# A change to a kernel

A Trainium2 kernel in raw Bass. Each change is traced through the code before it is run; then its result is given, and at the end why.

## The inputs

From the reference program:

~~~python
D_MODEL = 1024
BATCH = 1
SEQ = 2048
DEPTH = 1
CONV_WIDTH = D_MODEL // 2
CONV_KERNEL = 31
SSM_WIDTH = D_MODEL // 2
SSM_GROUP = 16
SSM_GROUPS = SSM_WIDTH // SSM_GROUP
SSM_STATE = 64
FFN_HIDDEN = ((8 * D_MODEL + 3 * 256 - 1) // (3 * 256)) * 256
IN_COLS = 2 * CONV_WIDTH + SSM_WIDTH + 2 * D_MODEL
N_MOD = 6
EPS = 1e-6
DT_MIN = 1e-3
DT_MAX = 1e-1
kernel_name = "hybrid_conv_s5_gated_block"
_drawn_inputs = setup_inputs
def setup_inputs(seed: int = 0) -> dict:
    key = jax.random.key(seed)
    ks = jax.random.split(key, 32)
    f32 = jnp.float32
    L, D, G, P, H = DEPTH, D_MODEL, SSM_GROUPS, SSM_STATE, SSM_GROUP
    def nrm(k, shape, fan_in):
        return jax.random.normal(k, shape, f32) * fan_in ** -0.5
    def gain(k, shape):
        return 1.0 + 0.05 * jax.random.normal(k, shape, f32)
    n_idx = jnp.arange(P, dtype=f32)
    a_re = -0.5 + 0.01 * jax.random.normal(ks[8], (L, G, P), f32)
    a_im = math.pi * n_idx[None, None, :] + 0.01 * jax.random.normal(ks[9], (L, G, P), f32)
    log_dt = jax.random.uniform(ks[10], (L, G), f32, math.log(DT_MIN), math.log(DT_MAX))
    return {
        "x": jax.random.normal(ks[0], (BATCH, SEQ, D), f32),
        "c": jax.random.normal(ks[1], (BATCH, D), f32),
        "w_ada": nrm(ks[2], (L, D, N_MOD * D), D) * 0.5,
        "b_ada": 0.02 * jax.random.normal(ks[3], (L, N_MOD * D), f32),
        "norm1_g": gain(ks[4], (L, D)),
        "w_in": nrm(ks[5], (L, D, IN_COLS), D),
        "conv_w": nrm(ks[6], (L, CONV_KERNEL, CONV_WIDTH), CONV_KERNEL),
        "conv_b": 0.02 * jax.random.normal(ks[7], (L, CONV_WIDTH), f32),
        "conv_ln_g": gain(ks[11], (L, CONV_WIDTH)),
        "conv_ln_b": 0.02 * jax.random.normal(ks[12], (L, CONV_WIDTH), f32),
        "conv_proj": nrm(ks[13], (L, CONV_WIDTH, D), CONV_WIDTH),
        "ssm_a_re": a_re,
        "ssm_a_im": a_im,
        "ssm_b_re": nrm(ks[14], (L, G, P, H), 2 * H),
        "ssm_b_im": nrm(ks[15], (L, G, P, H), 2 * H),
        "ssm_c_re": nrm(ks[16], (L, G, H, P), P),
        "ssm_c_im": nrm(ks[17], (L, G, H, P), P),
        "ssm_d": jax.random.normal(ks[18], (L, SSM_WIDTH), f32),
        "ssm_log_dt": log_dt,
        "ssm_glu": nrm(ks[19], (L, SSM_WIDTH, 2 * D), SSM_WIDTH),
        "w_out": nrm(ks[20], (L, D, D), D),
        "norm2_g": gain(ks[21], (L, D)),
        "w_ffn_in": nrm(ks[22], (L, D, 2 * FFN_HIDDEN), D),
        "w_ffn_out": nrm(ks[23], (L, FFN_HIDDEN, D), FFN_HIDDEN),
        "final_g": gain(ks[24], (D,)),
    }
def setup_inputs(seed=0):
    import zlib
    import numpy as np
    out = dict(_drawn_inputs(seed))
    spreads = {}
    factors = {'b_ada': 3.234,
     'norm1_g': 8.0,
     'conv_b': 8.0,
     'conv_ln_g': 8.0,
     'conv_ln_b': 25.82,
     'ssm_a_re': 64.0,
     'ssm_a_im': 64.0,
     'ssm_b_re': 64.0,
     'ssm_b_im': 64.0,
     'ssm_c_re': 64.0,
     'ssm_c_im': 64.0,
     'ssm_log_dt': 64.0,
     'norm2_g': 3.82}
    for name, (base, spread) in spreads.items():
        noise = np.random.default_rng([zlib.crc32(name.encode()), seed]).standard_normal(out[name].shape)
        drawn = base * np.exp(spread * noise) if base else spread * noise
        out[name] = __import__('jax').numpy.asarray(drawn.astype(out[name].dtype))
    for name, factor in factors.items():
        out[name] = (out[name] * factor).astype(out[name].dtype)
    return out
~~~

## The kernel

This version passes the check below. Parts that the changes do not touch are left out, as marked.

~~~python
from contextlib import ExitStack
import numpy as np
import concourse.bass as bass
from concourse import mybir
ALU = mybir.AluOpType
ACT = mybir.ActivationFunctionType
F32 = mybir.dt.float32
F32R = mybir.dt.float32r
BF16 = mybir.dt.bfloat16
I32 = mybir.dt.int32
P = 128
EPS = 1e-6
class Steps:
    def __init__(self, sem, phases):
        self.sem, self.at, self.base, self.per, self.names = sem, {}, {}, {}, {}
        total = 0
        for phase, times, segments in phases:
            n = 0
            names = []
            for seg, rep in segments:
                for j, name in enumerate(seg):
                    assert (phase, name) not in self.at, name
# ... lines 23 to 28 left out
    def step(self, phase, name):
        want = self.names[phase][self.next[phase]]
        assert want == name, f"{phase}: {name} where {want} stands"
        self.next[phase] += 1
        return self.sem, 1
    def again(self, phase):
        self.finished()
        self.next[phase] = 0
    def after(self, phase, b, name, it=0):
        at, width = self.at[phase, name]
        return self.sem, self.base[phase] + at + b * self.per[phase] + it * width
    def before(self, phase, b, name, it=0):
        at, width = self.at[phase, name]
        round_ = self.per[phase] if it is None else width
        v = self.base[phase] + at - round_
        assert v >= 0, (phase, name, v)
        return self.sem, v + b * self.per[phase] + (0 if it is None else it * width)
    def start(self, phase, b):
        return self.sem, self.base[phase] + b * self.per[phase]
    def finished(self):
        for phase, n in self.next.items():
            assert n in (0, len(self.names[phase])), (phase, self.names[phase][n])
def build(nc, x, c, w_ada, b_ada, norm1_g, w_in, conv_w, conv_b, conv_ln_g, conv_ln_b, conv_proj,
          ssm_a_re, ssm_a_im, ssm_b_re, ssm_b_im, ssm_c_re, ssm_c_im, ssm_d, ssm_log_dt, ssm_glu,
          w_out, norm2_g, w_ffn_in, w_ffn_out, final_g, out):
    SEQ, D = x.shape[1], x.shape[2]
    TAPS, CW = conv_w.shape[1], conv_w.shape[2]
    G, NST, HG = ssm_b_re.shape[1:]
    FF = w_ffn_out.shape[1]
    SW = G * HG
    TB = 512
    NB = SEQ // TB
    TT = TB // P
    KD = D // P
    KC = CW // P
    KS = SW // P
    KF = FF // P
    T = P // HG
    NC = TB // T
    GQ = 512 // NC
    NQ = G // GQ
    GT = P // HG
    HALO = TAPS - 1
    CH = 1024
    HALF = D // 2
    ADA = 3
    SLABS = [("pe", k, h, r) for k in range(5) for h in range(2) for r in range(2)]
# ... lines 76 to 78 left out
    first_gate = last_slab(1) + 1
    RAW, SPL = 3, 2
# ... lines 81 to 83 left out
    MIX_CHUNKS = [("in", o_ssm + m * P) for m in range(KS)]
# ... lines 85 to 91 left out
    NMIX = len(MIX_CHUNKS)
    FI = KF // 2
    NFFN = 2 * KF + 2 * (KF // 2)
    assert NMIX % (RAW * SPL) == 0 and NFFN % (RAW * SPL) == 0
    x2_d = nc.dram_tensor("x2_scratch", (SEQ, D), F32).ap()
    us_d = nc.dram_tensor("us_scratch", (SW, T, NC), F32).ap()
    ys_d = nc.dram_tensor("ys_scratch", (SW, T, NC), F32).ap()
    wt_d = nc.dram_tensor("wt_scratch", (P, G, P), F32).ap()
    vk_d = nc.dram_tensor("vk_scratch", (P, G, 2, P), F32).ap()
# ... lines 101 to 108 left out
    with ExitStack() as ctx:
        cursor = [(nc.sbuf_base + 63) // 64 * 64]
        def place(name, shape, dtype=F32, at=None):
            size = int(np.prod(shape[1:])) * (2 if dtype == BF16 else 4)
            off = cursor[0] if at is None else at
            t = nc.alloc_sbuf_tensor_at(name, list(shape), dtype, offset=off)
            if at is None:
                cursor[0] = (off + size + 63) // 64 * 64
            return t
# ... lines 118 to 210 left out
        nat_v = place("nat_v", [6 * KD + 3 * KD + 3 * KC, P])
# ... lines 212 to 219 left out
        bg = place("bg", [P, 2, D], at=dt_at)
# ... lines 221 to 226 left out
        bank = [ctx.enter_context(nc.psum_tensor(f"bank{i}", [P, 512], F32)) for i in range(8)]
        Z, Q = [0, 1, 2, 3], [4, 5, 6, 7]
        def sem(name):
            return ctx.enter_context(nc.semaphore(name))
        R = range
        norm_act = ["ns0", "ns1", "ns2", "ns3", "nsd"]
        norm_dve = ["nms", "nr", "nx0", "nx1", "nx2", "nx3"]
        h_steps = [f"h{k}" for k in R(KD)]
        h_act = [n for k in R(KD) for n in (f"hh{k}", f"h{k}")]
        h_dve = [f"hl{k}" for k in R(KD)]
        GL = [0, 2, 4, 7]
# ... lines 238 to 246 left out
            pe_mix += [["ln1"], ["ln2"], [], []][p]
        for p in R(KD // 2):
            pe_mix += [f"h{k}" for k in pair(p)] + [f"cp{m}" for m in pair(p)]
        for f in R(2):
            pe_mix += [f"oc{f}{j}" for j in R(KD // 2 - 1)] + [f"o{f}{i}" for i in R(TT)]
        pe_loop = ["fg0", "fu0", "fg1", "fu1"]
        pe_out = []
        for f in R(2):
            for j in R(KF // 2 - 1):
                pe_out += [f"fc{f}_{j}"] + ([f"h{j - 1}"] if f == 0 and 1 <= j <= KD else [])
            pe_out += [f"p{f}{i}" for i in R(TT)]
        ada_steps = lambda lo, hi: [f"ada{n}" for n in R(lo, hi) if SLABS[n][0] == "pe"]
        pe_pro = ["v0"] + ada_steps(0, ADA) + ["v1", "v2"] + ada_steps(ADA, first_gate) + ["mt", "ct0", "ct1"] + h_steps
        pe_pro += ada_steps(first_gate, last_slab(3) + 1) + [f"wt{n}" for n in R(8)]
        pe_pro += ada_steps(last_slab(3) + 1, len(SLABS)) + ["mt2", "sg0", "sg1"]
        pe_pro += [f"kk{n}" for n in R(8)]
        tensor = Steps(sem("tensor_done"), [
            ("pro", 1, [(pe_pro, 1)]), ("mix", NB, [(pe_mix, 1)]),
            ("ffn", NB, [(pe_loop, FI), (pe_out, 1)])])
        act_mix = [f"us{m}" for m in R(KS)] + [f"ug{m}" for m in R(KC)] + [f"S{q}" for q in R(NQ)]
        act_mix += gl(0, GL[3])
        for q in R(NQ):
            act_mix += [f"Y{q}", f"gl{GL[3] + q}"]
        act_mix += gl(GL[3] + NQ, 2 * KD - 2) + [f"{a}{m}" for m in R(KS) for a in ("gh", "ge")]
        act_mix += gl(2 * KD - 2, 2 * KD)
# ... lines 272 to 277 left out
        scal = Steps(sem("scalar_done"), [
            ("pro", 1, [(act_pro, 1)]), ("mix", NB, [(act_mix, 1)]), ("ffn", NB, [(act_out, 1)])])
        silu = Steps(sem("silu_done"), [("start", 1, [(["a", "b"], 1)]), ("ffn", NB, [(act_loop, FI)])])
        CUT = [[0, 13, 15, TAPS, TAPS], [0, 13, 15, TAPS, TAPS], [0, 12, 14, TAPS, TAPS], [0, 3, 6, TAPS, TAPS]]
        def conv_steps(part, tiles):
            longest = max(CUT[m][part + 1] - CUT[m][part] for m in tiles)
            return [(CUT[m][part] + n, m) for n in R(longest) for m in tiles if CUT[m][part] + n < CUT[m][part + 1]]
# ... lines 285 to 313 left out
        def is_z(n):
            return n[0] in "uzh" or n[:2] in ("gl", "cp") or n[:2] in ("fg", "fu")
# ... lines 316 to 330 left out
        def reader(phase, n):
            if n in pe_loop:
                return (silu, "fs" + n[2]) if n[:2] == "fg" else (hidden, "fm" + n[2])
            if n[:2] in ("us", "gl", "zb", "ug") or n[0] in "hSY":
                return scal, n
            if n == "ln2":
                return scal, "lsd"
            return vec, {"ua": "u" + n[2:], "ln": "cen3", "cp": "mc" + n[2:], "za": "ms" + n[2:],
                         "o0": "oa" + n[1:], "o1": "oa" + n[1:], "p0": "pa" + n[1:], "p1": "pa" + n[1:]}[n[:2]]
        order = {"pro": h_steps, "mix": pe_mix, "ffn": pe_loop + pe_out}
        def bank_free(phase, b, n, it=0):
            use = [m for m in order[phase] if plan.get((phase, m)) == plan[phase, n]]
            j = use.index(n)
            if j and not (n in pe_loop):
                who, step = reader(phase, use[j - 1])
                last = FI - 1 if use[j - 1] in pe_loop else 0
                return who.after(phase, b, step, last)
            if n in pe_loop:
                who, step = reader(phase, n)
                return who.before(phase, b, step, it)
            who, step = reader(phase, use[-1])
            return who.before(phase, b, step, None)
# ... lines 353 to 364 left out
        rows_in = sem("rows_in")
        small_in = sem("small_in")
        bg_in = sem("bg_in")
# ... lines 368 to 375 left out
        SMALL_LOADS = 4 + 4 + 1
        mark = {}
# ... lines 378 to 391 left out
        def chunk_used(phase, b, n, it=0):
            return tensor.after(phase, b, chunk_no[phase, n])
        block = ctx.enter_context(nc.Block())
        @block.vector
        def _(dve):
            v = nc.vector
            def link(ins, name=None):
                mark["n"] = mark.get("n", 0) + 1
                ins.then_inc(pro_v, 1)
                dve.wait_ge(pro_v, mark["n"])
                if name:
                    mark[name] = mark["n"]
            dve.wait_ge(consts, 6)
            TWO_PI = 2 * np.pi
            c1_ = float(np.float32(6.28125))
            c2_ = float(np.float32(TWO_PI - 6.28125))
            MAGIC = float(1.5 * 2 ** 23)
            PI_ = float(np.float32(3.1415925))
            def reduce_angle(dst, src, tmp):
                link(v.tensor_scalar(tmp, src, float(1 / TWO_PI), MAGIC, ALU.mult, ALU.add))
                link(v.tensor_scalar(tmp, tmp, MAGIC, None, ALU.subtract))
                link(v.scalar_tensor_tensor(out=dst, in0=tmp, scalar=-c1_, in1=src, op0=ALU.mult, op1=ALU.add))
                link(v.scalar_tensor_tensor(out=dst, in0=tmp, scalar=-c2_, in1=dst, op0=ALU.mult, op1=ALU.add))
                link(v.tensor_scalar(dst, dst, PI_, -PI_, ALU.min, ALU.max))
            def angles(table, tmp, angle, n, name):
                flat = lambda a: a.rearrange("p a b -> p (a b)")
                steps = iota_f[:, 0:n].unsqueeze(2).broadcast_to([P, n, G])
                link(v.tensor_tensor(table[:, 0, :, :], steps, angle.unsqueeze(1).broadcast_to([P, n, G]), ALU.mult))
                reduce_angle(flat(table[:, 0, :, :]), flat(table[:, 0, :, :]), flat(tmp[:, :, :]))
                x_ = flat(table[:, 0, :, :])
                link(v.scalar_tensor_tensor(out=flat(table[:, 1, :, :]), in0=x_, scalar=-1.0, in1=x_,
                                            op0=ALU.mult, op1=ALU.min), name)
            def wait_self(phase, b, name, it=0):
                dve.wait_ge(*vec.after(phase, b, name, it))
            def low(lo, src, hi, phase, step):
                v.tensor_tensor(lo, src, hi.bitcast(F32), ALU.subtract).then_inc(*vec.step(phase, step))
            def norm_scale(phase, b):
                dve.wait_ge(*scal.after(phase, b, "ns3"))
                v.tensor_scalar(ss[:], ss[:], 1.0 / D, EPS, ALU.mult, ALU.add).then_inc(*vec.step(phase, "nms"))
                dve.wait_ge(*scal.after(phase, b, "nsd"))
                v.reciprocal(rs[:], sd[:]).then_inc(*vec.step(phase, "nr"))
                wait_self(phase, b, "nr")
                for i in R(TT):
                    v.tensor_scalar(xs[:, i, :], xs[:, i, :], rs[:, i:i + 1], None, ALU.mult)\
                        .then_inc(*vec.step(phase, f"nx{i}"))
            def h_split(phase, b, k):
                dve.wait_ge(*scal.after(phase, b, f"h{k}"))
                low(h_lo[:, k, :], tr[k % 4][:], h_hi[:, k, :], phase, f"hl{k}")
            def scale_of(which):
                link(v.tensor_scalar(scale[which][:], mod[:, (2 * which + 1) * KD:(2 * which + 2) * KD],
                                     1.0, None, ALU.add))
                link(v.tensor_tensor(scale[which][:], scale[which][:], ng[:, which * KD:(which + 1) * KD],
                                     ALU.mult), f"scale{which}")
            def shift_and_scale(which):
                dve.wait_ge(*tensor.after("pro", 0, f"ada{last_slab((1, 4)[which])}"))
                link(v.tensor_copy(modrow[:], bank[5][0:4, :]), f"modrow{which}")
                dve.wait_ge(*tensor.after("pro", 0, ("mt", "mt2")[which]))
                by_row = lambda a: a.rearrange("p (r j) -> p r j", j=4)
                link(v.tensor_tensor(by_row(mod[:, 2 * which * KD:2 * (which + 1) * KD]),
                                     bank[6][:, 0:16].rearrange("p (j r) -> p r j", j=4),
                                     by_row(bmod[:, 3 * which * KD:(3 * which + 2) * KD]), ALU.add))
                scale_of(which)
            dve.wait_ge(*tensor.after("pro", 0, "v0"))
            nv = 6 * KD + 3 * KD + 3 * KC
            link(v.tensor_copy(vt[:], bank[0][:, 0:nv]), "vt")
            dve.wait_ge(*scal.after("pro", 0, "cs"))
            link(v.tensor_copy(zc[:, :, 3], cact[:]), "zc")
            dve.wait_ge(*tensor.after("pro", 0, "v2"))
            link(v.tensor_copy(sv[:, 0:2, :].rearrange("p a g -> p (a g)"), bank[1][:, 0:2 * G]))
            link(v.tensor_copy(cwt[:].rearrange("p m t -> p (m t)"), bank[2][:, 0:KC * TAPS]))
# ... lines 462 to 482 left out
            link(v.tensor_tensor(den, t0, t1, ALU.add))
            link(v.reciprocal(den, den))
            link(v.tensor_tensor(t0, nr, ar, ALU.mult))
            link(v.tensor_tensor(t1, e_i, ai, ALU.mult))
            link(v.tensor_tensor(qr, t0, t1, ALU.add))
            link(v.tensor_tensor(qr, qr, den, ALU.mult))
            link(v.tensor_tensor(t0, e_i, ar, ALU.mult))
            link(v.tensor_tensor(t1, nr, ai, ALU.mult))
            link(v.tensor_tensor(qi, t0, t1, ALU.subtract))
            link(v.tensor_tensor(qi, qi, den, ALU.mult))
            def by_h(a):
                return a.unsqueeze(2).broadcast_to([P, G, HG])
            dve.wait_ge(small_in, SMALL_LOADS * 16)
            link(v.tensor_tensor(b1[:], bx1[:], by_h(qr), ALU.mult))
            link(v.tensor_tensor(ptmp[:], bx2[:], by_h(qi), ALU.mult))
            link(v.scalar_tensor_tensor(out=flat2(b1), in0=flat2(ptmp), scalar=sign[:, 0:1], in1=flat2(b1),
                                        op0=ALU.mult, op1=ALU.add))
            link(v.tensor_tensor(b2[:], bx2[:], by_h(qr), ALU.mult))
            link(v.tensor_tensor(ptmp[:], bx1[:], by_h(qi), ALU.mult))
            link(v.scalar_tensor_tensor(out=flat2(b2), in0=flat2(b2), scalar=sign[:, 0:1], in1=flat2(ptmp),
                                        op0=ALU.mult, op1=ALU.subtract))
            norm_scale("pro", 0)
            shift_and_scale(0)
            dve.wait_ge(*tensor.after("pro", 0, "ct1"))
            link(v.tensor_scalar(flat2(c1), bank[3][:], nsign[:, 0:1], None, ALU.mult))
            link(v.tensor_scalar(flat2(c2), bank[4][:], -1.0, None, ALU.mult), "cc")
            for s in R(T):
                j = T - 1 - s
                link(v.tensor_tensor(wm[:, :, s, :], b1[:], by_h(jer[:, j, :]), ALU.mult))
                link(v.tensor_tensor(ptmp[:], b2[:], by_h(jei[:, j, :]), ALU.mult))
                link(v.tensor_tensor(wm[:, :, s, :], wm[:, :, s, :], ptmp[:], ALU.add), "wm" if s == T - 1 else None)
            for k in R(KD):
                h_split("pro", 0, k)
            for j in R(T + 1):
                link(v.tensor_tensor(vm[:, :, j, :], c1[:], by_h(jer[:, j, :]), ALU.mult))
                link(v.tensor_tensor(ptmp[:], c2[:], by_h(jei[:, j, :]), ALU.mult))
                link(v.tensor_tensor(vm[:, :, j, :], vm[:, :, j, :], ptmp[:], ALU.add), "vm" if j == T else None)
            dve.wait_ge(bg_in, 32)
            for h in R(2):
                cols = slice(h * HALF, (h + 1) * HALF)
                dve.wait_ge(*tensor.after("pro", 0, f"ada{SLABS.index(('pe', 2, h, 1))}"))
                link(v.tensor_tensor(g1b[:, cols], bank[(4, 7)[h]][:], bg[:, 0, cols], ALU.add), f"g1b{h}")
            shift_and_scale(1)
            for h in R(2):
                cols = slice(h * HALF, (h + 1) * HALF)
                dve.wait_ge(*tensor.after("pro", 0, f"sg{h}"))
                link(v.tensor_tensor(g2b[:, cols], bank[6 + h][:], bg[:, 1, cols], ALU.add), "g2b")
            link(v.tensor_tensor(ddiag[:], ident[0:HG, 0:HG].unsqueeze(1).broadcast_to([HG, G, HG]),
                                 dvec[:].unsqueeze(2).broadcast_to([HG, G, HG]), ALU.mult))
            dve.wait_ge(*scal.after("pro", 0, "kk7"))
            link(v.tensor_tensor(kst[:, :, T - 1, :], kst[:, :, T - 1, :], ddiag[:], ALU.add), "kst")
            def mixers(b):
                def conv(part, tiles=R(KC)):
                    for t, m in conv_steps(part, tiles):
                        src = uc[:, m, t:t + TB]
                        w = cwt[:, m, t:t + 1]
                        if t == 0:
                            wait_self("mix", b, f"u{m}")
                            ins = v.tensor_scalar(yc[:, m, :], src, w, cvec[:, 0, m:m + 1], ALU.mult, ALU.add)
                        else:
                            wait_self("mix", b, f"c{t - 1}_{m}")
                            ins = v.scalar_tensor_tensor(out=yc[:, m, :], in0=src, scalar=w, in1=yc[:, m, :],
                                                         op0=ALU.mult, op1=ALU.add)
                        ins.then_inc(*vec.step("mix", f"c{t}_{m}"))
# ... lines 547 to 551 left out
                def quarter(a, q, lo, hi_):
                    return a[:, q * GQ:(q + 1) * GQ, lo:hi_]
                def table(t, q, lo, hi_):
                    return t[:, lo:hi_, q * GQ:(q + 1) * GQ].rearrange("p k g -> p g k")
                def by_g(a):
                    return a.rearrange("p (g k) -> p g k", g=GQ)
# ... lines 558 to 598 left out
                def gated_ssm(p):
                    for m in pair(p):
                        dve.wait_ge(*scal.after("mix", b, f"zb{m}"))
                        if p:
                            wait_self("mix", b, f"mt{m - 2}")
                        v.tensor_tensor(dt_[m % 2][:], bank[plan["mix", f"za{m}"]][:], tr[m % 2][:], ALU.mult)\
                            .then_inc(*vec.step("mix", f"ms{m}"))
                    for m in pair(p):
                        wait_self("mix", b, f"ms{m}")
                        v.tensor_tensor(sg_s[:, m, :], dt_[m % 2][:], sg_s[:, m, :], ALU.mult)\
                            .then_inc(*vec.step("mix", f"mt{m}"))
                def channel_sum(dst, src, name):
                    for m in R(1, KC):
                        if m > 1:
                            wait_self("mix", b, f"{name}{m - 1}")
                        v.tensor_tensor(dst, dst if m > 1 else src[:, 0, :], src[:, m, :], ALU.add)\
                            .then_inc(*vec.step("mix", f"{name}{m}"))
# ... lines 616 to 636 left out
                for p in R(KD // 2):
                    for k in pair(p):
                        h_split("mix", b, k)
                    for m in pair(p):
                        dve.wait_ge(*tensor.after("mix", b, f"cp{m}"))
                        wait_self("mix", b, f"ml{m - 2}" if p else f"mt{KD - 2 + m}")
                        v.tensor_tensor(dt_[m % 2][:], bank[plan["mix", f"cp{m}"]][:], sg_c[:, m, :], ALU.mult)\
                            .then_inc(*vec.step("mix", f"mc{m}"))
# ... lines 645 to 711 left out
        def _(act):
            s = nc.scalar
            def load_vectors():
                for n, src in enumerate((ssm_a_re[0], ssm_a_im[0])):
                    for half in R(2):
                        yield act.dma_start(nat_a[n * G:(n + 1) * G, half * NST:(half + 1) * NST], src)
                yield act.dma_start(sv[:, 2, :], ssm_log_dt[0].partition_broadcast(P))
                for m in R(KC):
                    yield act.dma_start(nat_w[m * TAPS:(m + 1) * TAPS, :], conv_w[0][:, m * P:(m + 1) * P])
            def load_small():
                for n, (re, im) in enumerate(((ssm_c_re, ssm_c_im), (ssm_c_im, ssm_c_re))):
                    flat = lambda a: a[0].rearrange("g h p -> (g h) p").rearrange("(t q) p -> q t p", q=P)
                    yield act.dma_start(cx[:, n, :, 0:NST], flat(re))
                    yield act.dma_start(cx[:, n, :, NST:], flat(im))
                for half in R(2):
                    rows = slice(half * NST, (half + 1) * NST)
                    for dst, src in ((bx1, (ssm_b_re, ssm_b_im)[half]), (bx2, (ssm_b_im, ssm_b_re)[half])):
                        yield act.dma_start(dst[rows, :, :], src[0].rearrange("g p h -> p g h"))
                with nc.allow_non_contiguous_dma(reason="the skip's diagonal, 512 values"):
                    yield act.dma_start(dvec[:], ssm_d[0].rearrange("(g h) -> h g", h=HG))
            mark["vectors"] = mark["small"] = 0
            for ins in load_vectors():
                ins.then_inc(vectors_in, 16)
                mark["vectors"] += 16
            def load_xs(src, row):
                for i in R(TT):
                    act.dma_start(xs[:, i, :], src[bass.ds(row + i * P, P), :]).then_inc(xs_in, 16)
            def norm_stats(phase, b, n_loads):
                act.wait_ge(xs_in, n_loads)
                for i in R(TT):
                    if i:
                        act.wait_ge(*scal.after(phase, b, f"ns{i - 1}"))
                    s.activation(junk[:], xs[:, i, :], ACT.Square, accum_out=ss[:, i:i + 1])\
                        .then_inc(*scal.step(phase, f"ns{i}"))
                act.wait_ge(*vec.after(phase, b, "nms"))
                s.activation(sd[:], ss[:], ACT.Sqrt).then_inc(*scal.step(phase, "nsd"))
            def h_tile(phase, b, k, slot, which, free):
                act.wait_ge(*tensor.after(phase, b, f"h{k}"))
                if free:
                    act.wait_ge(*free)
                for dst, step in ((h_hi[:, k, :], f"hh{k}"), (tr[slot][:], f"h{k}")):
                    s.activation(dst, bank[plan[phase, f"h{k}"]][:], ACT.Identity, scale=scale[which][:, k:k + 1],
                                 bias=mod[:, 2 * which * KD + k:2 * which * KD + k + 1])\
                        .then_inc(*scal.step(phase, step))
            act.wait_ge(consts, 6)
            act.wait_ge(pro_v, mark["vt"])
            s.activation(cact[:], c_in, ACT.Silu).then_inc(*scal.step("pro", "cs"))
            act.wait_ge(vectors_in, mark["vectors"])
            s.activation(sv[:, 2, :], sv[:, 2, :], ACT.Exp).then_inc(*scal.step("pro", "dt"))
            for ins in load_small():
                ins.then_inc(small_in, 16)
                mark["small"] += 16
            assert mark["small"] == SMALL_LOADS * 16
            load_xs(x_d, 0)
            act.wait_ge(pro_v, mark["jargs"])
            s.activation(jexp[:], jexp[:], ACT.Exp).then_inc(*scal.step("pro", "ej"))
            s.activation(mag_t[:], sv[:, 4, :], ACT.Exp, scale=float(T)).then_inc(*scal.step("pro", "m8"))
            s.activation(jei[:], jarg[:, 0, :, :], ACT.Sin).then_inc(*scal.step("pro", "sj"))
            s.activation(jer[:], jarg[:, 1, :, :], ACT.Sin, bias=half_pi[:, 0:1]).then_inc(*scal.step("pro", "cj"))
            act.wait_ge(pro_v, mark["kargs"])
            s.activation(sin_t[:], karg[:, 0, :, :], ACT.Sin, scale=nsign[:, 0:1]).then_inc(*scal.step("pro", "sk"))
            s.activation(cos_t[:], karg[:, 1, :, :], ACT.Sin, bias=half_pi[:, 0:1]).then_inc(*scal.step("pro", "ck"))
            for n, off in enumerate((2 * D, 5 * D)):
                act.dma_start(bg[:, n, :], b_ada[0][off:off + D].partition_broadcast(P)).then_inc(bg_in, 16)
            norm_stats("pro", 0, 64)
            act.wait_ge(pro_v, mark["scale0"])
            act.wait_ge(*scal.after("pro", 0, "ck"))
            for k in R(KD):
                h_tile("pro", 0, k, k % 4, 0, vec.after("pro", 0, f"hl{k - 4}") if k >= 4 else None)
            for n in R(8):
                act.wait_ge(*tensor.after("pro", 0, f"wt{n}"))
                s.activation(wm[:, 4 * n:4 * n + 4, :, :].rearrange("p g s h -> p (g s h)"), bank[n % 4][:], ACT.Copy)\
                    .then_inc(*scal.step("pro", f"wt{n}"))
            for n in R(8):
                act.wait_ge(*tensor.after("pro", 0, f"kk{n}"))
                s.activation(kst[:, 4 * n:4 * n + 4, T - 1:, :],
                             bank[n % 4][0:HG, :].rearrange("p (g s h) -> p g s h", g=4, s=T), ACT.Copy).then_inc(*scal.step("pro", f"kk{n}"))
            act.wait_ge(*scal.after("pro", 0, "wt7"))
            act.dma_start(wt_d, wm[:].rearrange("p g s h -> p g (s h)")).then_inc(mat_out, 16)
            act.wait_ge(pro_v, mark["vm"])
            act.dma_start(vk_d[:, :, 0, :], vm[:, :, 1:, :].rearrange("p g s h -> p g (s h)")).then_inc(mat_out, 16)
            act.wait_ge(pro_v, mark["kst"])
            act.wait_ge(acc_done, 5)
            for t in R(T):
# ... lines 796 to 798 left out
            def exchange(dst, src, landed):
                for to, half in ((0, 1), (1, 0)):
                    d, s_ = (a[i * NST:(i + 1) * NST] for a, i in ((dst, to), (src, half)))
                    if len(src.shape) == 3:
                        d = d.rearrange("p (g k) -> p g k", g=GQ)
                    act.dma_start(d, s_).then_inc(landed, 16)
            def mixers(b, next_x, row, which):
                act.wait_ge(mat_out, 16 * (2 + T))
                for m in R(KS):
# ... lines 808 to 827 left out
                def gate(i):
                    act.wait_ge(*tensor.after("mix", b, f"gl{i}"))
                    dst = (sg_c if i < KD else sg_s)[:, i % KD, :]
                    s.activation(dst, bank[plan["mix", f"gl{i}"]][:], ACT.Sigmoid).then_inc(*scal.step("mix", f"gl{i}"))
# ... lines 832 to 866 left out
                def gate_b(p):
                    for m in pair(p):
                        act.wait_ge(*tensor.after("mix", b, f"zb{m}"))
                        act.wait_ge(*vec.after("mix", b, f"ms{m - 2}" if p else f"ysl{m}"))
                        s.activation(tr[m % 2][:], bank[plan["mix", f"zb{m}"]][:], ACT.Sigmoid)\
                            .then_inc(*scal.step("mix", f"zb{m}"))
# ... lines 873 to 907 left out
            for i in R(TT):
                act.wait_ge(x2_out[i], 1 + 16 * 2 * NB)
            act.dma_start(fgb[:], final_g.partition_broadcast(P)).then_inc(fg_in, 16)
            with act.Fori(0, NB) as b:
                act.wait_ge(final_out, 1 + 64 * b)
# ... lines 913 to 937 left out
        def _(pe):
            t = nc.tensor
            pe.wait_ge(consts, 6)
            pe.wait_ge(rows_in, 16 * 7)
            def vectors(*which):
                for n in which:
                    src = (nat_v, nat_a, nat_w)[n]
                    rows = src.shape[0]
                    t.transpose(bank[n][:, 0:rows], src[:], ident[0:rows, 0:rows])\
                        .then_inc(*tensor.step("pro", f"v{n}"))
            vectors(0)
            def modulation(lo, hi):
                for n in R(lo, hi):
                    who, kind, half, rows = SLABS[n]
                    if who != "pe":
                        continue
                    pe.wait_ge(ada_in[n % ADA], 16 * (n // ADA + 1))
                    for j in R(KD // 2):
                        k = rows * KD // 2 + j
                        if kind == 2:
                            ins = t.matmul(bank[(4, 7)[half]][:], cbc[:, k, :], ada[n % ADA][:, j, :],
                                           start=(k == 0), stop=(k == KD - 1))
                        else:
                            r = 2 * (kind % 3) + half
                            ins = t.matmul(bank[5][0:4, :], zc[:, k, 3 - r:7 - r], ada[n % ADA][:, j, :],
                                           start=(r == 0 and k == 0), stop=(r == 3 and k == KD - 1))
                    ins.then_inc(*tensor.step("pro", f"ada{n}"))
            def transposes(phase, b, k, free=True):
                if free:
                    pe.wait_ge(*bank_free(phase, b, f"h{k}"))
                if k == 0:
                    pe.wait_ge(*vec.after(phase, b, f"nx{TT - 1}"))
                for i in R(TT):
                    ins = t.transpose(bank[plan[phase, f"h{k}"]][:, i * P:(i + 1) * P], xs[:, i, k * P:(k + 1) * P],
                                      ident[:])
                ins.then_inc(*tensor.step(phase, f"h{k}"))
            pe.wait_ge(pro_v, mark["zc"])
            modulation(0, ADA)
            pe.wait_ge(vectors_in, mark["vectors"])
            vectors(1, 2)
            modulation(ADA, first_gate)
            def modulation_by_feature(which):
                pe.wait_ge(pro_v, mark[f"modrow{which}"])
                for j in R(4):
                    ins = t.transpose(bank[6][:, 4 * j:4 * j + 4], modrow[:, j * P:(j + 1) * P], ident[0:4, 0:4])
                ins.then_inc(*tensor.step("pro", ("mt", "mt2")[which]))
            modulation_by_feature(0)
            pe.wait_ge(small_in, mark["small"])
            for n in R(2):
                for j in R(4):
                    ins = t.transpose(bank[3 + n][:, j * P:(j + 1) * P], cx[:, n, j, :], ident[:])
                ins.then_inc(*tensor.step("pro", f"ct{n}"))
            pe.wait_ge(pro_v, mark["cc"])
            for k in R(KD):
                if k >= 4:
                    pe.wait_ge(*scal.after("pro", 0, f"h{k - 4}"))
                transposes("pro", 0, k, free=False)
            pe.wait_ge(pro_v, mark["cbc"])
            modulation(first_gate, last_slab(3) + 1)
            pe.wait_ge(pro_v, mark["wm"])
            for n in R(8):
                pe.wait_ge(*scal.after("pro", 0, f"wt{n - 4}" if n >= 4 else f"h{4 + n}"))
                for j in R(4):
                    ins = t.transpose(bank[n % 4][:, j * P:(j + 1) * P],
                                      wm[:, 4 * n + j, :, :].rearrange("p s h -> p (s h)"), ident[:])
                ins.then_inc(*tensor.step("pro", f"wt{n}"))
            modulation(last_slab(3) + 1, len(SLABS))
            modulation_by_feature(1)
            pe.wait_ge(acc_done, 4)
            pe.wait_ge(pro_v, mark["scale1"])
            for h in R(2):
                t.matmul(bank[6 + h][:], ones[:], acc[:, h, :], start=True, stop=True)\
                    .then_inc(*tensor.step("pro", f"sg{h}"))
            pe.wait_ge(pro_v, mark["vm"])
            for n in R(8):
                pe.wait_ge(*scal.after("pro", 0, f"kk{n - 4}" if n >= 4 else f"wt{4 + n}"))
# ... lines 1014 to 1017 left out
                ins.then_inc(*tensor.step("pro", f"kk{n}"))
            pe.wait_ge(*scal.after("pro", 0, "kk7"))
            pe.wait_ge(*vec.after("pro", 0, f"hl{KD - 1}"))
            def three(dst, wh, wl, xh, xl, first, last):
                t.matmul(dst, wh, xh, start=first, stop=False)
                t.matmul(dst, wh, xl, start=False, stop=False)
                return t.matmul(dst, wl, xh, start=False, stop=last)
            def mixers(b):
                chunk = [0]
                def next_chunk():
                    chunk[0] += 1
                    pe.wait_ge(split_done, RAW + b * NMIX + chunk[0])
                    return (chunk[0] - 1) % SPL
                def layer(name, ws, first_col, width, kt, xh, xl):
                    pe.wait_ge(*bank_free("mix", b, name))
                    hi = w_hi[ws][:].rearrange("p (k n) -> p k n", n=width)
                    lo = w_lo[ws][:].rearrange("p (k n) -> p k n", n=width)
                    for k in R(kt):
                        ins = three(bank[plan["mix", name]][:], hi[:, k, first_col:first_col + P],
                                    lo[:, k, first_col:first_col + P], xh[:, k, :], xl[:, k, :], k == 0, k == kt - 1)
                    ins.then_inc(*tensor.step("mix", name))
                def gates(*tiles):
                    for i in tiles:
                        layer(f"gl{i}", next_chunk(), 0, P, KD, h_hi, h_lo)
                ssm_use = [0]
                def next_ssm():
                    n = ssm_use[0]
                    ssm_use[0] += 1
                    pe.wait_ge(ssm_in[n % 3], 16 * (4 * b + n // 3 + 1))
                    return ssm_m[n % 3]
                for m in R(KS):
                    layer(f"us{m}", next_chunk(), 0, P, KD, h_hi, h_lo)
                for m in R(KC):
                    layer(f"ua{m}", next_chunk(), 0, P, KD, h_hi, h_lo)
                    layer(f"ug{m}", next_chunk(), 0, P, KD, h_hi, h_lo)
                pe.wait_ge(pro_v, mark["g2b"])
                pe.wait_ge(u8_in, 16 * T * (b + 1))
                for q in R(NQ):
# ... lines 1056 to 1075 left out
                def two_tiles(name, p, xh, xl):
                    slot = next_chunk()
                    for j in R(2):
                        layer(f"{name}{2 * p + j}", slot, j * P, 2 * P, KC, xh, xl)
                def mean(name, src):
                    pe.wait_ge(*bank_free("mix", b, name))
                    t.matmul(bank[plan["mix", name]][:], mean_w[:], src, start=True, stop=True)\
                        .then_inc(*tensor.step("mix", name))
# ... lines 1084 to 1141 left out
                def next_chunk():
                    chunk[0] += 1
                    pe.wait_ge(split_done, RAW + NB * NMIX + b * NFFN + chunk[0])
                    return (chunk[0] - 1) % SPL
                def next_h(f, j):
                    if f == 0 and 1 <= j <= KD:
                        transposes("ffn", b, j - 1)
# ... lines 1149 to 1173 left out
        def _(pool):
# ... lines 1175 to 1199 left out
            for i, n in enumerate(mine):
                _, kind, half, rows = SLABS[n]
                slab, a = ada[n % ADA], acc[:, half, :]
                pool.wait_ge(ada_in[n % ADA], 16 * (n // ADA + 1))
                if i:
                    pool.wait_ge(acc_done, i)
# ... lines 1206 to 1217 left out
            pool.wait_ge(*tensor.after("pro", 0, f"h{KD - 1}"))
# ... lines 1219 to 1239 left out
                        s_, v_ = tensor.before("ffn", b, chunk_no["ffn", NFFN + m], None)
                    elif m <= 2 * KF:
                        s_, v_ = tensor.after("ffn", b, pe_loop[(m - 1) % 4], (m - 1) // 4)
                    else:
                        s_, v_ = chunk_used("ffn", b, m)
                    pool.wait_ge(s_, v_)
                    src, hi, lo = raw[n % RAW], w_hi[n % SPL], w_lo[n % SPL]
                    g.tensor_tensor(hi[:], src[:], zeros, ALU.add).then_inc(hi_done, 1)
                    pool.wait_ge(hi_done, first + n + 1)
                    g.tensor_tensor(lo[:], src[:], hi[:].bitcast(F32), ALU.subtract).then_inc(split_done, 1)
        @block.sync
        def _(sp):
            for row, src in ((0, b_ada[0]), (6 * KD, c[0]), (7 * KD, norm1_g[0]), (8 * KD, norm2_g[0]),
                             (9 * KD, conv_b[0]), (9 * KD + KC, conv_ln_g[0]), (9 * KD + 2 * KC, conv_ln_b[0])):
                n = src.shape[0] // P
                sp.dma_start(nat_v[row:row + n, :], src.rearrange("(k p) -> k p", p=P)).then_inc(rows_in, 16)
            of_pool_so_far = 0
            for n, (who, kind, half, rows) in enumerate(SLABS):
                if n >= ADA and SLABS[n - ADA][0] == "pe":
                    sp.wait_ge(*tensor.after("pro", 0, f"ada{n - ADA}"))
                elif n >= ADA:
                    of_pool_so_far += 1
                    sp.wait_ge(slab_read, of_pool_so_far)
                col = kind * D + half * HALF
                sp.dma_start(ada[n % ADA][:], ada_d[:, rows * KD // 2:(rows + 1) * KD // 2, col:col + HALF])\
                    .then_inc(ada_in[n % ADA], 16)
            sp.wait_ge(*tensor.after("pro", 0, "sg1"))
            def load(n, key, number):
                dst = raw[n % RAW]
                sp.wait_ge(split_done, number + 1)
                if key[0] == "in":
                    d, src = dst[:].rearrange("p (k n) -> p k n", n=P), win_d[:, :, key[1]:key[1] + P]
# ... lines 1272 to 1279 left out
                else:
                    d = dst[:].rearrange("p (k n) -> p k n", n=HALF)
                    src = fout_d[:, 2 * key[2]:2 * key[2] + 2, key[1] * HALF:(key[1] + 1) * HALF]
                sp.dma_start(d, src).then_inc(raw_in[n % RAW], 16)
            with sp.Fori(0, NB) as b:
                ssm_user = [f"S{q}" for q in R(NQ)] + [f"Y{q}" for q in R(NQ) for _ in R(2)]
                def load_ssm(n):
                    if n >= 3:
                        sp.wait_ge(*tensor.after("mix", b, ssm_user[n - 3]))
                    else:
                        sp.wait_ge(*tensor.start("mix", b))
                    if n < NQ:
                        src = wt_d[:, n * GQ:(n + 1) * GQ, :].rearrange("p g n -> p (g n)")
                    else:
                        m = n - NQ
                        src = vk_d[:, m * GQ // 2:(m + 1) * GQ // 2, :, :].rearrange("p g a n -> p (g a n)")
                    sp.dma_start(ssm_m[n % 3][:], src).then_inc(ssm_in[n % 3], 16)
                ahead = {8: [0, 1, 2], 16: [3], 17: [4, 5, 6], 24: [7, 8], 25: [9, 10], 26: [11]}
                for n, key in enumerate(MIX_CHUNKS):
                    if n == min(ahead):
                        sp.wait_ge(mat_out, 16 * (2 + T))
                    for m in ahead.get(n, []):
                        load_ssm(m)
# ... lines 1303 to 1313 left out
INPUTS = ["x", "c", "w_ada", "b_ada", "norm1_g", "w_in", "conv_w", "conv_b", "conv_ln_g", "conv_ln_b",
          "conv_proj", "ssm_a_re", "ssm_a_im", "ssm_b_re", "ssm_b_im", "ssm_c_re", "ssm_c_im",
          "ssm_d", "ssm_log_dt", "ssm_glu", "w_out", "norm2_g", "w_ffn_in", "w_ffn_out", "final_g"]
def kernel(**inputs):
# ... lines 1318 to 1321 left out
    for name in INPUTS:
        a = np.ascontiguousarray(inputs[name])
        arrays[f"in_{name}"] = a
        args.append(nc.dram_tensor(f"in_{name}", a.shape, mybir.dt.from_np(a.dtype), kind="ExternalInput").ap())
    shape = inputs["x"].shape
    args.append(nc.dram_tensor("out_0", shape, F32, kind="ExternalOutput").ap())
# ... lines 1328 to 1331 left out
~~~

## The check

Each version is built for the chip and then run in the instruction-level simulator with its race detector on. The run must end, and the outputs must be finite and agree with the reference within bounds. A version can fail by a data race, a semaphore race, a deadlock, NaN or inf, wrong values, a read of memory that it has not written, or a refusal by the build. The simulator fills memory that was never written with NaN and refuses most reads of bytes that still belong to an earlier tile. The race detector takes semaphore waits and drains, with what follows from them, as order. Queue order serves between TensorE's matmuls and transposes, except in the row-tile case below; on another engine it does not order a compute instruction's write after an earlier compute instruction's read, whatever the distance. It also counts as data races, when nothing orders them, two engines on one PSUM bank and 32-partition quadrant, reads included; two matmuls from different row tiles of one tiling mode into one bank and quadrant; and two Pool instructions in which different Q7 cores both read or both write the same 16 partitions, the cores being counted from each operand's start partition. A wait on an engine's compute instruction covers its earlier compute instructions. Most reads of SBUF or PSUM bytes last written under another tensor's name are refused, padding included.

## Change 1, to the kernel above

~~~diff
--- before.py
+++ after.py
@@ -256,7 +256,7 @@
                 pe_out += [f"fc{f}_{j}"] + ([f"h{j - 1}"] if f == 0 and 1 <= j <= KD else [])
             pe_out += [f"p{f}{i}" for i in R(TT)]
         ada_steps = lambda lo, hi: [f"ada{n}" for n in R(lo, hi) if SLABS[n][0] == "pe"]
-        pe_pro = ["v0"] + ada_steps(0, ADA) + ["v1", "v2"] + ada_steps(ADA, first_gate) + ["mt", "ct0", "ct1"] + h_steps
+        pe_pro = ["v0"] + ada_steps(0, ADA) + ["v1", "v2"] + ada_steps(ADA, first_gate) + ["mt"] + h_steps + ["ct0", "ct1"]
         pe_pro += ada_steps(first_gate, last_slab(3) + 1) + [f"wt{n}" for n in R(8)]
         pe_pro += ada_steps(last_slab(3) + 1, len(SLABS)) + ["mt2", "sg0", "sg1"]
         pe_pro += [f"kk{n}" for n in R(8)]
@@ -492,6 +492,8 @@
             link(v.tensor_tensor(qi, qi, den, ALU.mult))
             def by_h(a):
                 return a.unsqueeze(2).broadcast_to([P, G, HG])
+            norm_scale("pro", 0)
+            shift_and_scale(0)
             dve.wait_ge(small_in, SMALL_LOADS * 16)
             link(v.tensor_tensor(b1[:], bx1[:], by_h(qr), ALU.mult))
             link(v.tensor_tensor(ptmp[:], bx2[:], by_h(qi), ALU.mult))
@@ -501,8 +503,6 @@
             link(v.tensor_tensor(ptmp[:], bx1[:], by_h(qi), ALU.mult))
             link(v.scalar_tensor_tensor(out=flat2(b2), in0=flat2(b2), scalar=sign[:, 0:1], in1=flat2(ptmp),
                                         op0=ALU.mult, op1=ALU.subtract))
-            norm_scale("pro", 0)
-            shift_and_scale(0)
             dve.wait_ge(*tensor.after("pro", 0, "ct1"))
             link(v.tensor_scalar(flat2(c1), bank[3][:], nsign[:, 0:1], None, ALU.mult))
             link(v.tensor_scalar(flat2(c2), bank[4][:], -1.0, None, ALU.mult), "cc")
@@ -758,26 +758,26 @@
             s.activation(cact[:], c_in, ACT.Silu).then_inc(*scal.step("pro", "cs"))
             act.wait_ge(vectors_in, mark["vectors"])
             s.activation(sv[:, 2, :], sv[:, 2, :], ACT.Exp).then_inc(*scal.step("pro", "dt"))
-            for ins in load_small():
-                ins.then_inc(small_in, 16)
-                mark["small"] += 16
-            assert mark["small"] == SMALL_LOADS * 16
             load_xs(x_d, 0)
             act.wait_ge(pro_v, mark["jargs"])
             s.activation(jexp[:], jexp[:], ACT.Exp).then_inc(*scal.step("pro", "ej"))
             s.activation(mag_t[:], sv[:, 4, :], ACT.Exp, scale=float(T)).then_inc(*scal.step("pro", "m8"))
             s.activation(jei[:], jarg[:, 0, :, :], ACT.Sin).then_inc(*scal.step("pro", "sj"))
             s.activation(jer[:], jarg[:, 1, :, :], ACT.Sin, bias=half_pi[:, 0:1]).then_inc(*scal.step("pro", "cj"))
+            for ins in load_small():
+                ins.then_inc(small_in, 16)
+                mark["small"] += 16
+            assert mark["small"] == SMALL_LOADS * 16
             act.wait_ge(pro_v, mark["kargs"])
             s.activation(sin_t[:], karg[:, 0, :, :], ACT.Sin, scale=nsign[:, 0:1]).then_inc(*scal.step("pro", "sk"))
             s.activation(cos_t[:], karg[:, 1, :, :], ACT.Sin, bias=half_pi[:, 0:1]).then_inc(*scal.step("pro", "ck"))
-            for n, off in enumerate((2 * D, 5 * D)):
-                act.dma_start(bg[:, n, :], b_ada[0][off:off + D].partition_broadcast(P)).then_inc(bg_in, 16)
             norm_stats("pro", 0, 64)
             act.wait_ge(pro_v, mark["scale0"])
             act.wait_ge(*scal.after("pro", 0, "ck"))
             for k in R(KD):
                 h_tile("pro", 0, k, k % 4, 0, vec.after("pro", 0, f"hl{k - 4}") if k >= 4 else None)
+            for n, off in enumerate((2 * D, 5 * D)):
+                act.dma_start(bg[:, n, :], b_ada[0][off:off + D].partition_broadcast(P)).then_inc(bg_in, 16)
             for n in R(8):
                 act.wait_ge(*tensor.after("pro", 0, f"wt{n}"))
                 s.activation(wm[:, 4 * n:4 * n + 4, :, :].rearrange("p g s h -> p (g s h)"), bank[n % 4][:], ACT.Copy)\
@@ -982,16 +982,17 @@
                     ins = t.transpose(bank[6][:, 4 * j:4 * j + 4], modrow[:, j * P:(j + 1) * P], ident[0:4, 0:4])
                 ins.then_inc(*tensor.step("pro", ("mt", "mt2")[which]))
             modulation_by_feature(0)
+            for k in R(KD):
+                if k >= 4:
+                    pe.wait_ge(*scal.after("pro", 0, f"h{k - 4}"))
+                transposes("pro", 0, k, free=False)
             pe.wait_ge(small_in, mark["small"])
+            pe.wait_ge(*scal.after("pro", 0, f"h{KD - 1}"))
             for n in R(2):
                 for j in R(4):
                     ins = t.transpose(bank[3 + n][:, j * P:(j + 1) * P], cx[:, n, j, :], ident[:])
                 ins.then_inc(*tensor.step("pro", f"ct{n}"))
             pe.wait_ge(pro_v, mark["cc"])
-            for k in R(KD):
-                if k >= 4:
-                    pe.wait_ge(*scal.after("pro", 0, f"h{k - 4}"))
-                transposes("pro", 0, k, free=False)
             pe.wait_ge(pro_v, mark["cbc"])
             modulation(first_gate, last_slab(3) + 1)
             pe.wait_ge(pro_v, mark["wm"])
@@ -1249,12 +1250,13 @@
                     g.tensor_tensor(lo[:], src[:], hi[:].bitcast(F32), ALU.subtract).then_inc(split_done, 1)
         @block.sync
         def _(sp):
-            for row, src in ((0, b_ada[0]), (6 * KD, c[0]), (7 * KD, norm1_g[0]), (8 * KD, norm2_g[0]),
-                             (9 * KD, conv_b[0]), (9 * KD + KC, conv_ln_g[0]), (9 * KD + 2 * KC, conv_ln_b[0])):
-                n = src.shape[0] // P
-                sp.dma_start(nat_v[row:row + n, :], src.rearrange("(k p) -> k p", p=P)).then_inc(rows_in, 16)
             of_pool_so_far = 0
             for n, (who, kind, half, rows) in enumerate(SLABS):
+                if n == 2:
+                    for row, src in ((0, b_ada[0]), (6 * KD, c[0]), (7 * KD, norm1_g[0]), (8 * KD, norm2_g[0]),
+                                     (9 * KD, conv_b[0]), (9 * KD + KC, conv_ln_g[0]), (9 * KD + 2 * KC, conv_ln_b[0])):
+                        tiles = src.shape[0] // P
+                        sp.dma_start(nat_v[row:row + tiles, :], src.rearrange("(k p) -> k p", p=P)).then_inc(rows_in, 16)
                 if n >= ADA and SLABS[n - ADA][0] == "pe":
                     sp.wait_ge(*tensor.after("pro", 0, f"ada{n - ADA}"))
                 elif n >= ADA:
~~~

### Trace

1. Hunks in order.
 - `pe_pro`: the names `ct0`, `ct1` move behind `h_steps`.
 - DVE: `norm_scale("pro", 0)` and `shift_and_scale(0)` move ahead of the `small_in` wait (`xs`, `ss`, `rs`, `modrow`, `mod`, banks 5 and 6, `pro_v`).
 - ACT: `load_small()` moves behind the `cj` activation (`cx`, `bx1`, `bx2`, `dvec`, `small_in`); the `bg` loads move behind the `h_tile` loop (`bg_in`).
 - PE: the eight `h` transposes move ahead of `ct0`, `ct1`; a wait on scalar `h7` is added (banks 3 and 4).
 - SP: the seven `nat_v` loads move into the slab loop at n = 2 (`rows_in`).

2. Step names. Does the PE code still meet the assertion in `step`? The code emits `mt`, then h0..h7, then ct0, ct1, then `modulation(first_gate, ...)`. The list is `["mt"] + h_steps + ["ct0", "ct1"]`, then `ada_steps(first_gate, ...)`. They agree, and the thresholds of `tensor.after` are computed from the list. On DVE, `nms`, `nr`, `nx0..3` still come before `hl0..7`, so that relative order is kept.

3. SP. Slabs 0 and 1 load first, then the seven row loads, then slab 2. Can SP stall before them? The first slab wait needs `n >= ADA`, that is n = 3, so the row loads go out unblocked. PE's `rows_in` wait of 16 * 7 = 112 is met by seven increments of 16. The renamed `tiles` leaves `n` intact for `ada[n % ADA]`. This is closed.

4. DVE's early block. `norm_scale` waits for scalar `ns3`. ACT reaches `norm_stats` after `pro_v` reaches `mark["kargs"]`. The lines from `link(v.tensor_tensor(den, t0, t1, ALU.add))` onward are printed and do not set `kargs`, and nothing after the moved block sets it, so that mark lies in front of the block (lines 462 to 482 are left out). `nms` then lets ACT do `nsd`, `nr` follows, and `nx0..3` follow. `shift_and_scale(0)` waits for the last `ada` slab before the gate and for `mt`, both ahead of the h transposes on PE; `modrow0` is linked before PE's `mt` transpose needs it. No circle here, and `scale0` is reached.

5. The first h tiles. PE issues transposes h0..h3 after vector `nx3`; for k < 4 there is no scalar wait. ACT passes `scale0` and `ck`, and for k = 0..3 `free` is `None`, so it writes `h_hi` and `tr[0..3]` and increments `h0..h3`. PE's k = 4..7 wait on scalar `h0..h3`, so all eight transposes complete.

6. The middle trip on ACT, k = 4. The call is `h_tile("pro", 0, k, k % 4, 0, vec.after("pro", 0, f"hl{k - 4}") if k >= 4 else None)`. Slot 0 of `tr` is reused, so ACT waits for vector `hl0` before `hh4`. Who increments `hl0`? On DVE only `h_split("pro", 0, 0)`, in the loop that stands after the `wm` loop.

7. What stands ahead of that loop on DVE? The order after the change is: `norm_scale`, `shift_and_scale`, `small_in` wait, `b1` and `b2` work, then `dve.wait_ge(*tensor.after("pro", 0, "ct1"))`, then `c1`, `c2`, the T = 8 trips of `wm`, then `h_split`. The diff leaves the `ct1` wait and the `h_split` loop in place. So `hl0` needs `ct1`.

8. And what does `ct1` need on PE? The new line is `pe.wait_ge(*scal.after("pro", 0, f"h{KD - 1}"))`, that is scalar `h7`, ahead of both `ct` transposes. Scalar `h7` needs h4 first, since ACT runs its waits in program order. The circle is: PE at `ct0` waits for scalar `h7`; ACT at k = 4 waits for vector `hl0`; DVE waits for tensor `ct1`.

9. Could another increment open it? `small_in` is met: `load_small()` is issued on ACT before `kargs`, far ahead of k = 4, with nine loads of 16. Vector counts before `hl0` total only `nms` to `nx3` among the printed steps; `hl` steps are the ones counted by `vec`, while `c1`, `c2`, `wm` go through `pro_v`. The scalar threshold for `h7` lies above what ACT can post before k = 4. In the old order `ct1` preceded the h transposes and carried no scalar `h` wait, so that edge was absent.

10. The rest, briefly. Bank 3 shared between h3, h7 and `ct0` is what the new wait orders. The moved `bg` loads land behind k = 7 on ACT and are never reached; `bg` lies at `dt_at`, whose other users are partly left out. `load_small` is issued later; its destinations are placed in left-out lines.

11. Weighing: the circle of step 8 is certain on every schedule, involves printed lines only, and stops PE, ACT and DVE in the prologue. Any race from the moved loads would be only possible. The forecast is a deadlock.

Verdict before the run: it deadlocks (chance of passing: 2 in 100).

### Result

The version deadlocked.

~~~text
DeadlockException: Deadlock detected!
simulate(): machine quiescent with 35 timeline(s) still parked — deadlock:
  core 0 I-2379: parked on SemWait { wait: SyncWait { sync_type: semaphore, id: 103, ant_name: Some("vector_done"), wait_mode: sem_ge_imm, wait_value: Some(15), wait_reg: None }, receive_overhead_ns: 8 }
  core 0 I-290: parked on SemWait { wait: SyncWait { sync_type: semaphore, id: 100, ant_name: Some("tensor_done"), wait_mode: sem_ge_imm, wait_value: Some(22), wait_reg: None }, receive_overhead_ns: 7 }
[cut]
~~~

## Trying a fix

Step 8 found this circle. `tensor_done` 22 is likely `ct1`, which DVE awaits (11 counts through `ada`, `mt`, `h0..h7`, `ct0`, `ct1`). The `vector_done` 15 wait is likely ACT's at k = 4 for `hl0`, part of the circle. `ct0` must wait only for `h3`, bank 3's previous user.

~~~diff
--- before.py
+++ after.py
@@ -257,5 +257,5 @@
             pe_out += [f"p{f}{i}" for i in R(TT)]
         ada_steps = lambda lo, hi: [f"ada{n}" for n in R(lo, hi) if SLABS[n][0] == "pe"]
-        pe_pro = ["v0"] + ada_steps(0, ADA) + ["v1", "v2"] + ada_steps(ADA, first_gate) + ["mt"] + h_steps + ["ct0", "ct1"]
+        pe_pro = ["v0"] + ada_steps(0, ADA) + ["v1", "v2"] + ada_steps(ADA, first_gate) + ["mt"] + h_steps[:4] + ["ct0", "ct1"] + h_steps[4:]
         pe_pro += ada_steps(first_gate, last_slab(3) + 1) + [f"wt{n}" for n in R(8)]
         pe_pro += ada_steps(last_slab(3) + 1, len(SLABS)) + ["mt2", "sg0", "sg1"]
@@ -983,10 +983,8 @@
                 ins.then_inc(*tensor.step("pro", ("mt", "mt2")[which]))
             modulation_by_feature(0)
-            for k in R(KD):
-                if k >= 4:
-                    pe.wait_ge(*scal.after("pro", 0, f"h{k - 4}"))
+            for k in R(4):
                 transposes("pro", 0, k, free=False)
             pe.wait_ge(small_in, mark["small"])
-            pe.wait_ge(*scal.after("pro", 0, f"h{KD - 1}"))
+            pe.wait_ge(*scal.after("pro", 0, "h3"))
             for n in R(2):
                 for j in R(4):
@@ -994,4 +992,7 @@
                 ins.then_inc(*tensor.step("pro", f"ct{n}"))
             pe.wait_ge(pro_v, mark["cc"])
+            for k in R(4, KD):
+                pe.wait_ge(*scal.after("pro", 0, f"h{k - 4}"))
+                transposes("pro", 0, k, free=False)
             pe.wait_ge(pro_v, mark["cbc"])
             modulation(first_gate, last_slab(3) + 1)
~~~

Scalar `h3` needs no `hl` step, so `ct1` completes, DVE reaches `hl0`, and ACT passes k = 4. The `cc` wait keeps `h7` off bank 3 until `c1` is read, and tensor `h7` again implies `cc` for Pool. The step list follows the new order. The remaining risk is overlapping placement in left-out lines: `h_hi` and `tr` are now written before the small inputs are used. That is possible but less likely than a pass. Chance of passing: 77 in 100.

The patched version passed the check.

The run confirms that the patch cures the ring; it was not run on a chip. The `cc` wait before `h4` orders more than bank 3 needs, as likely only `h7` returns there. Given up: `h4` to `h7` no longer precede `ct0`. "`ct0` must wait only for `h3`" holds only in the new order; in the failing one `h7` came last. Both readings rest on the left-out `plan`, and the count of 22 on left-out `SLABS` lines. Placing the `vector_done` 15 wait at `hl0` rests on left-out lines too, and the printed part of the message does not name the engine that waits there.

## Why change 1 failed

Each queue waits in its own program order, so a wait also needs all that its producer's queue awaits first; the printed code gives those orders. In the kernel that passed before, `ct0` and `ct1` stood ahead of the h transposes and had no scalar h wait, so the ring had no such edge. A chip would hang too: the Trainium skill's "Debugging Trainium Hangs" names unsatisfiable semaphore waits as a cause.

The trace in hindsight. Step 8 decided it, on steps 6 and 7, and these hold. Step 4's place for `kargs` is an inference past left-out lines, and step 10's sharing of bank 3 rests on `plan`, whose lines are left out; neither carries the finding of a ring. Step 9 counts only printed vector steps. The moved `bg` and small loads stayed open in step 10; the patched version keeps those moves and passed the same check.

To carry over. When a change moves a block on one engine and adds a wait to another's completion, follow that completion back through each engine's program order, slot reuse included, to see whether it depends on the moved block's own step.
